# A change to a kernel

A Trainium2 kernel in raw Bass. Each change is traced through the code before it is run; then its result is given, and at the end why.

## The inputs

From the reference program:

~~~python
D_MODEL = 1024
BATCH = 1
SEQ = 256
DEPTH = 1
DEC_BATCH = 8
DEC_SEQ = 8
PAST_LEN = 2048
PAGE_SIZE = 128
N_MEM = 256
D_A = D_MODEL // 2
CONV_A = 3
D_B = D_MODEL // 2
CONV_B = 31
N_XHEADS = 4
XHEAD_DIM = D_MODEL // 8
D_X = N_XHEADS * XHEAD_DIM
N_BRANCH = 3
D_IN = 3 * D_A + 2 * D_B + D_X + N_BRANCH * D_MODEL
N_EXPERTS = 32
TOP_K = 4
D_FF = D_MODEL
SWIGLU_LIMIT = 7.0
SWIGLU_ALPHA = 1.702
MOE_BLOCK = 128
EPS = 1e-5
kernel_name = 'hybrid_gatedconv_conformer_memxattn_moe_step'
_drawn_inputs = setup_inputs
def setup_inputs(seed: int = 0) -> dict:
    key = jax.random.key(seed)
    ks = jax.random.split(key, 40)
    D = D_MODEL
    L = DEPTH
    def nrm(k, shape, scale):
        return scale * jax.random.normal(k, shape, jnp.float32)
    return {
        'x_prompt': nrm(ks[0], (BATCH, SEQ, D), 1.0),
        'x_sample': nrm(ks[1], (DEC_BATCH, DEC_SEQ, D), 1.0),
        'mem_prompt': nrm(ks[2], (BATCH, N_MEM, D), 1.0),
        'state_conv_a': nrm(ks[3], (L, DEC_BATCH, CONV_A - 1, D_A), 1.0),
        'state_conv_b': nrm(ks[4], (L, DEC_BATCH, CONV_B - 1, D_B), 0.5),
        'cache_mem_k': nrm(ks[5], (L, DEC_BATCH, N_MEM, N_XHEADS, XHEAD_DIM), 1.0),
        'cache_mem_v': nrm(ks[6], (L, DEC_BATCH, N_MEM, N_XHEADS, XHEAD_DIM), 1.0),
        'norm_mix': 1.0 + nrm(ks[7], (L, D), 0.02),
        'w_in': nrm(ks[8], (L, D, D_IN), D ** -0.5),
        'w_conv_a': nrm(ks[9], (L, CONV_A, D_A), CONV_A ** -0.5),
        'w_out_a': nrm(ks[10], (L, D_A, D), D_A ** -0.5),
        'w_conv_b': nrm(ks[11], (L, CONV_B, D_B), CONV_B ** -0.5),
        'b_conv_b': nrm(ks[12], (L, D_B), 0.02),
        'ln_conv_b_g': 1.0 + nrm(ks[13], (L, D_B), 0.02),
        'ln_conv_b_b': nrm(ks[14], (L, D_B), 0.02),
        'w_out_b': nrm(ks[15], (L, D_B, D), D_B ** -0.5),
        'norm_mem': 1.0 + nrm(ks[16], (L, D), 0.02),
        'w_mem_kv': nrm(ks[17], (L, D, 2 * D_X), D ** -0.5),
        'w_out_x': nrm(ks[18], (L, D_X, D), D_X ** -0.5),
        'w_o': nrm(ks[19], (L, D, D), D ** -0.5),
        'norm_ffn': 1.0 + nrm(ks[20], (L, D), 0.02),
        'w_router': nrm(ks[21], (L, D, N_EXPERTS), D ** -0.5),
        'b_router': nrm(ks[22], (L, N_EXPERTS), 0.01),
        'w_gu': nrm(ks[23], (L, N_EXPERTS, D, 2 * D_FF), D ** -0.5),
        'b_gu': nrm(ks[24], (L, N_EXPERTS, 2 * D_FF), 0.01),
        'w_dn': nrm(ks[25], (L, N_EXPERTS, D_FF, D), D_FF ** -0.5),
        'b_dn': nrm(ks[26], (L, N_EXPERTS, D), 0.01),
        'norm_final': 1.0 + nrm(ks[27], (D,), 0.02),
    }
def setup_inputs(seed=0):
    import zlib
    import numpy as np
    out = dict(_drawn_inputs(seed))
    spreads = {}
    factors = {'ln_conv_b_b': 2.735,
     'norm_mem': 2.854,
     'b_router': 3.011,
     'b_gu': 8.0,
     'b_dn': 8.0,
     'norm_final': 9.64,
     'ln_conv_b_g': 2.717}
    for name, (base, spread) in spreads.items():
        noise = np.random.default_rng([zlib.crc32(name.encode()), seed]).standard_normal(out[name].shape)
        drawn = base * np.exp(spread * noise) if base else spread * noise
        out[name] = __import__('jax').numpy.asarray(drawn.astype(out[name].dtype))
    for name, factor in factors.items():
        out[name] = (out[name] * factor).astype(out[name].dtype)
    return out
~~~

## The kernel

This version passes the check below. Parts that the changes do not touch are left out, as marked.

~~~python
import concourse.bass as bass
from concourse import mybir
from contextlib import ExitStack
F32 = mybir.dt.float32
I32 = mybir.dt.int32
U32 = mybir.dt.uint32
ALU = mybir.AluOpType
ACT = mybir.ActivationFunctionType
AX = mybir.AxisListType
P = 128
D = 1024
KT = D // P
SEQ = 256
NS, LS = 8, 8
T = SEQ + NS * LS
TT = 3
ROWS = [P, P, T - 2 * P]
CH = 512
CT = CH // P
CA, CB = 3, 31
HEADS, HD = 4, 128
MEM = 256
NE, TOPK = 32, 4
# ... lines 24 to 30 left out
PADA, PADB = CA - 1, CB - 1
EXTA = PADA + SEQ + NS * (PADA + LS)
EXTB = PADB + SEQ + NS * (PADB + LS)
CHUNKS = ["val", "gate", "c", "h", "k", "v", "q", "b",
# ... lines 35 to 41 left out
STREAM = [(0, c) for c in range(4)]
# ... lines 43 to 45 left out
AT = {ec: m for m, ec in enumerate(STREAM)}
# ... lines 47 to 67 left out
def program(nc, a, o, ctx):
    def sb(name, shape, dt=F32):
        return ctx.enter_context(nc.sbuf_tensor(name, shape, dt))
    def sem(name):
        return ctx.enter_context(nc.semaphore(name))
    ring = sb("ring", [P, SLOTS, 4096])
    X = sb("X", [P, TT, D])
    XN = sb("XN", [P, TT, D])
    arena = sb("arena", [P, 19872])
    PS = ctx.enter_context(nc.psum_tensor("PS", [P, 8, 512], F32))
    def view(at, *dims):
        n = 1
        for d in dims:
            n *= d
        v = arena[:, at:at + n]
        names = "abcdef"[:len(dims)]
        if len(dims) > 1:
            v = v.rearrange(f"p ({' '.join(names)}) -> p {' '.join(names)}",
                            **{names[i]: dims[i] for i in range(1, len(dims))})
        return v
    hT = view(0, KT, T)
    extB = view(2560, CT, EXTB)
    convB = view(4920, CT, T)
    extA = view(6200, CT, EXTA)
    convA = view(7552, CT, T)
    QW = T + 24
    qT = view(8832, HEADS, QW)
    stA = view(8832, CH)
    rowsW = view(8832 + 512, CH)
    merged = view(10208, KT, T)
    memx = view(10208, 2, D)
# ... lines 99 to 104 stand in the diff
    junk = view(16864, D)
    pT = view(17888, 2, 2, MEM)
    stB = view(17888, 2, CH)
    newB = view(17888, CT, NS * PADB)
    newA = view(17888 + CT * NS * PADB, CT, NS * PADA)
    tmp = view(18912, 2, T)
    tmp2 = view(19552, T)
    xnf = XN[:, :, :].rearrange("p a b -> p (a b)")
    oT = xnf[:, 0:HEADS * T].rearrange("p (h t) -> p h t", h=HEADS)
    kTs = xnf[:, HEADS * T:HEADS * T + D].rearrange("p (h m) -> p h m", h=HEADS)
    xf = X[:, :, :].rearrange("p a b -> p (a b)")
# ... lines 116 to 135 left out
    gsel = view(9860, TT, TOPK)
    gden = view(9872, TT)
    gates = view(9876, TT, TOPK)
    GD = view(9888, TT, NE)
    hits = view(9984, TOPK, NE)
    rowdest = view(10112, NE)
    gbuf = view(10208, 2, 512)
    ubuf = view(11232, 2, 512)
    TG = [view(12256 + NE * i, NE).bitcast(I32) for i in range(2)]
    ZI = [view(12320 + 2 * NE * i, 2, NE).bitcast(I32) for i in range(2)]
    h2T = view(12768, 2, KT, P)
# ... lines 147 to 153 stand in the diff
    actT = view(13792, 2, 4, P)
    XG = view(15328, D)
    Zs = view(16352, 2, 512)
    bias = view(17376, D)
    nffnB = view(18400, D)
    normfin = view(18400, D)
    final = XN
    ident = sb("ident", [P, P])
    ones = sb("ones", [P, P])
    onesC = sb("onesC", [P, P])
    before = sb("before", [P, P])
    iota_e = sb("iota_e", [P, NE])
    iota_r = sb("iota_r", [P, NE])
    iota_s = sb("iota_s", [P, WIN])
# ... lines 168 to 174 stand in the diff
    ss = sb("ss", [P, 8])
    rstd = sb("rstd", [P, 8])
    eps = sb("eps", [P, 1])
    mx = sb("mx", [P, 12, 2])
    sm = sb("sm", [P, 12, 2])
    WB, WA, BB, LG, LB = 0, CB, CB + CA, CB + CA + 1, CB + CA + 2
    def zA(ct=slice(None)):
        return extA[:, ct, PADA + SEQ:EXTA].rearrange("p c (s l) -> p c s l", s=NS) if isinstance(ct, slice) \
            else extA[:, ct, PADA + SEQ:EXTA].rearrange("p (s l) -> p s l", s=NS)
    def zB(ct=slice(None)):
# ... lines 185 to 191 stand in the diff
    x_normed, mem_normed = sem("x_normed"), sem("mem_normed")
    xt_done, xt_read, mt_done, mt_read = sem("xt_done"), sem("xt_read"), sem("mt_done"), sem("mt_read")
    st_in_done, st_in_read = sem("st_in_done"), sem("st_in_read")
    z_done, z_read, pool_mul = sem("z_done"), sem("z_read"), sem("pool_mul")
    kv_done, kv_read, kt_done, kt_read = sem("kv_done"), sem("kv_read"), sem("kt_done"), sem("kt_read")
    so_packed, so_done, so_read = sem("so_packed"), sem("so_done"), sem("so_read")
    dve_chain, act_chain = sem("dve_chain"), sem("act_chain")
    convb_done, conva_done = sem("convb_done"), sem("conva_done")
    mean_done, centred, squared, var_done, ln_std, ln_scaled, branchB = (
        sem(s) for s in ("mean_done", "centred", "squared", "var_done", "ln_std", "ln_scaled", "branchB"))
    sc_done, mx_ready, exp_done, p_ready = sem("sc_done"), sem("mx_ready"), sem("exp_done"), sem("p_ready")
    pt_done, pt_read, o_done, o_read = sem("pt_done"), sem("pt_read"), sem("o_done"), sem("o_read")
    kts_done, kts_read = sem("kts_done"), sem("kts_read")
    y_done, gated, merged_ready, wo_done, x2_ready = (
        sem(s) for s in ("y_done", "gated", "merged_ready", "wo_done", "x2_ready"))
    ffn_sq, ffn_normed, ht_done, ht_read, logits_done = (
        sem(s) for s in ("ffn_sq", "ffn_normed", "ht_done", "ht_read", "logits_done"))
    top_ready, exp4, masks_ready, pos_done, cnt_done, cnt_ready = (
        sem(s) for s in ("top_ready", "exp4", "masks_ready", "pos_done", "cnt_done", "cnt_ready"))
    nffn_in, bias_in, h_out = (sem(s) for s in ("nffn_in", "bias_in", "h_out"))
    gates_ready, summed = (sem(s) for s in ("gates_ready", "summed"))
    bdn_in, dense_ready, gt_done, gt_ready, bd_done, bd_added = (
        sem(s) for s in ("bdn_in", "dense_ready", "gt_done", "gt_ready", "bd_done", "bd_added"))
    yr_in = [sem(f"yr_in{i}") for i in range(TOPK)]
    fin_in, fin_out = sem("fin_in"), sem("fin_out")
    def expert_sems(tag):
        names = ("chunk_used", "gathered", "xt_turned", "xT_ready", "gu_done", "g_ready", "gu_read", "sig_done",
                 "prod", "act_ready", "ta_done", "actT_ready", "dn_done", "zs_ready", "scattered",
                 "shifted", "listed", "table_done", "tg_ready", "dest_ready", "moved", "zi_ready")
        return {s: sem(tag + s) for s in names}
    over_loaded = [sem(f"over_loaded{i}") for i in range(RING)]
    main, over = expert_sems(""), expert_sems("over_")
    over_back = sem("over_back")
# ... lines 225 to 231 stand in the diff
    wdn = a["w_dn"][0].rearrange("e (t p) n -> e p t n", p=P)
    ck = a["cache_mem_k"][0].rearrange("s (p m) h d -> p s (m h d)", p=P)
    cv = a["cache_mem_v"][0].rearrange("s (p m) h d -> p s (m h d)", p=P)
    x_p = a["x_prompt"][0].rearrange("(t p) d -> p t d", p=P)
    x_s = a["x_sample"].rearrange("s l d -> (s l) d")
    def slot(n, k):
        return ring[:, slot_of(n), :].rearrange("p (k n) -> p k n", k=k)
    def moe_ring(m, k):
        s = moe_slot(m)
        v = ring[:, s, :] if s < SLOTS else ring_low[:, s - SLOTS, :]
        return v.rearrange("p (k n) -> p k n", k=k)
# ... lines 243 to 245 left out
    def turn_half(tt, half):
        if tt < 2:
            return PS[:, (6, 0)[tt] + half, :].rearrange("p (k t) -> p k t", k=4)
        return PS[:, 2 + half, 0:256].rearrange("p (k t) -> p k t", k=4)
    def moe_loaded(m):
        s = moe_slot(m)
        return loaded[s] if s < SLOTS else low_in[s - SLOTS]
# ... lines 253 to 264 stand in the diff
                sp.wait_ge(*used_up[CHUNKS[n - SLOTS]])
            if name in ZCOL:
                sp.dma_start(slot(n, KT), w_in[:, :, ZCOL[name]:ZCOL[name] + 512]).then_inc(loaded[slot_of(n)], 16)
            elif name in ("k", "v"):
                c = 512 * (name == "v")
                sp.dma_start(slot(n, KT), w_kv[:, :, c:c + 512]).then_inc(loaded[slot_of(n)], 16)
            elif name[0] == "o":
                w = a["w_out_" + name[1].lower()][0].rearrange("(t p) n -> p t n", p=P)
                sp.dma_start(slot(n, 4), w).then_inc(loaded[slot_of(n)], 16)
            elif name[0] == "s":
# ... lines 275 to 281 left out
        used_up = {name: (z_done, 4 * (i + 1)) for i, name in enumerate(("val", "gate", "c", "h", "q", "b"))}
        used_up |= {"k": (kv_done, 2), "v": (kv_done, 4), "s0": (o_done, HEADS + 2), "s1": (o_done, HEADS + 4),
                    "s2": (o_done, HEADS + 6), "s3": (o_done, HEADS + 8), "wo0": (wo_done, 3), "wo1": (wo_done, 3)}
        for i, b in enumerate("ABX"):
# ... lines 286 to 291 stand in the diff
                    sp.dma_start(o[name][0, 0].rearrange("(t p) h d -> p t (h d)", p=P), kvn[:, :, i, :]) \
                        .then_inc(outs, 16)
                sp.wait_ge(so_read, 5)
                for i in range(2):
                    sp.dma_start(o["new_b_sample"][0, 4 * i:4 * i + 4].rearrange("s r c -> (s r) c"),
                                 outB[0:4 * PADB, i, :]).then_inc(outs, 16)
                sp.dma_start(o["new_b_prompt"][0, 0], outBp[0:PADB, :]).then_inc(outs, 16)
                sp.dma_start(o["new_a_sample"][0].rearrange("s r c -> (s r) c"), outA[0:NS * PADA, :]) \
                    .then_inc(outs, 16)
                sp.dma_start(o["new_a_prompt"][0, 0], outAp[0:PADA, :]).then_inc(outs, 16)
                sp.wait_ge(outs, 16 * 7)
                sp.dma_start(X[:, 0:2, :], x_p).then_inc(x_again, 16)
                sp.dma_start(X[0:ROWS[2], 2, :], x_s).then_inc(x_again, 16)
# ... lines 305 to 312 left out
        for m in range(RING):
            if m < SLOTS:
                sp.wait_ge(*used_up[CHUNKS[NMIX - SLOTS + m]])
# ... lines 316 to 321 left out
        for w in range(1, WINDOWS):
            with sp.If(most > WIN * w):
                for m in range(NCH):
                    if m >= RING:
                        free(over, w - 1, m - RING)
                    elif w == 1:
# ... lines 328 to 334 left out
                sp.nop()
            sp.nop()
        for m in range(RING, NCH):
# ... lines 338 to 353 stand in the diff
        nc.gpsimd.memset(before[:], 1.0)
        nc.gpsimd.memset(eps[:], EPS)
        nc.gpsimd.memset(onesC[:], 1.0 / CH)
        nc.gpsimd.memset(ones[:], 1.0).then_inc(consts, 1)
        pool.wait_ge(consts, 1)
        nc.gpsimd.affine_select(out=ident[:], in_=ident[:], compare_op=ALU.not_equal, fill=1.0, base=0,
                                pattern=[[-1, P]], channel_multiplier=1).then_inc(consts, 1)
# ... lines 361 to 367 left out
        nc.gpsimd.iota(worth[:, :, :, 1], [[2 * P, TT], [-2 * T, TOPK]], base=2 * T * (TOPK - 1) - SKIP,
                       channel_multiplier=2, allow_small_or_imprecise_dtypes=True).then_inc(consts, 1)
        nc.gpsimd.memset(extA[:, :, 0:PADA], 0.0)
        nc.gpsimd.memset(extB[:, :, 0:PADB], 0.0).then_inc(consts, 1)
# ... lines 372 to 377 left out
        for ct in range(CT):
            product(4 + ct, extB[:, ct, PADB:PADB + SEQ], zB(ct)[:, :, PADB:], ct)
        for ct in range(CT):
# ... lines 381 to 384 left out
        nc.gpsimd.tensor_copy(newA[:].rearrange("p c (s r) -> p c s r", s=NS), zA()[:, :, :, LS:]).then_inc(so_packed, 1)
        for ct in range(CT):
            pool.wait_ge(conva_done, ct + 1)
            product(20 + ct, convA[:, ct, 0:SEQ], convA[:, ct, SEQ:T].rearrange("p (s l) -> p s l", s=NS), 8 + ct)
        def gather(sems, v, e):
            if 32 * v + e:
                pool.wait_ge(sems["xt_turned"], NE * v + e)
            nc.gpsimd.indirect_dma_start(
                out=XG[:], out_offset=None, in_=h_rows,
                in_offset=bass.IndirectOffsetOnAxis(ap=TG[int(sems is over)][:, e:e + 1], axis=0),
                bounds_check=T - 1, oob_is_err=False).then_inc(sems["gathered"], 16)
        def scatter(sems, v, e):
            pool.wait_ge(sems["zs_ready"], NE * v + e + 1)
            for b in range(2):
                nc.gpsimd.indirect_dma_start(
                    out=y_half, out_offset=bass.IndirectOffsetOnAxis(ap=ZI[int(sems is over)][:, b, e:e + 1], axis=0),
                    in_=Zs[:, b, :], in_offset=None,
                    bounds_check=2 * TOPK * T - 1, oob_is_err=False).then_inc(sems["scattered"], 16)
# ... lines 403 to 414 left out
        pool.wait_ge(h_out, 48)
# ... lines 416 to 419 left out
                window(over, w - 1)
                pool.nop()
            pool.nop()
# ... lines 423 to 463 stand in the diff
            zj[0] += 1
            act.wait_ge(z_done, j + 1)
            return j, PS[:, j % 2, 0:T]
        def split(dst_p, dst_s, z):
            nc.scalar.activation(dst_p, z[:, 0:SEQ], ACT.Copy)
            return nc.scalar.activation(dst_s, z[:, SEQ:T].rearrange("p (s l) -> p s l", s=NS), ACT.Copy)
        def to_tmp(func, free_at=None):
            j, z = z_tile()
            if free_at is not None:
                act.wait_ge(*free_at)
            nc.scalar.activation(tmp[:, j % 2, :], z, func).then_inc(z_read, 1)
# ... lines 475 to 480 stand in the diff
            j, z = z_tile()
            split(extA[:, ct, PADA:PADA + SEQ], zA(ct)[:, :, PADA:], z).then_inc(z_read, 1)
        for ct in range(CT):
            to_tmp(ACT.Copy, (pool_mul, 4 + ct - 1))
        for i in range(4):
            act.wait_ge(kv_done, i + 1)
            nc.scalar.activation(kvn[:, i % 2, i // 2, :], PS[:, 4 + i, :], ACT.Copy).then_inc(kv_read, 1)
        for i in range(2):
# ... lines 489 to 495 stand in the diff
            nc.scalar.activation(dst[0:n, :], PS[0:n, 6 + i % 2, :], ACT.Copy).then_inc(so_read, 1)
        for h in range(HEADS):
            j, z = z_tile()
            nc.scalar.activation(qT[:, h, 0:T], z, ACT.Copy).then_inc(z_read, 1)
        for ct in range(CT):
            to_tmp(ACT.Copy, (pool_mul, 8 + max(ct - 1, 0)))
        act.wait_ge(centred, 1)
        nc.scalar.activation(sq[:], convB[:], ACT.Square).then_inc(squared, 1)
        SC = float(HD) ** -0.5
        def exps(i, units, psum, dst):
            for u in range(units):
                last = nc.scalar.activation(dst[:, u, :], psum[:, u * MEM:(u + 1) * MEM], ACT.Exp,
                                            bias=mx[:, i, u:u + 1], scale=SC, accum_out=sm[:, i, u:u + 1])
# ... lines 509 to 513 left out
        nc.scalar.activation(rs[:], PS[:, 3, 0:T], ACT.Sqrt, bias=eps[:]).then_inc(ln_std, 1)
# ... lines 515 to 521 left out
        for ct in range(CT):
            nc.scalar.activation(convB[:, ct, :], convB[:, ct, :], ACT.Silu, bias=CW[:, ct, LB:LB + 1],
                                 scale=CW[:, ct, LG:LG + 1]).then_inc(branchB, 1)
# ... lines 525 to 528 left out
        def keys_t(s):
            act.wait_ge(kts_done, s + 1)
            act.wait_ge(sc_done, HEADS + s)
            nc.scalar.activation(kTs[:].rearrange("p h m -> p (h m)"), PS[:, 4:6, :].rearrange("p a b -> p (a b)"),
                                 ACT.Copy).then_inc(kts_read, 1)
# ... lines 534 to 558 left out
        act.dma_start(nffnB[:], a["norm_ffn"].partition_broadcast(P)).then_inc(nffn_in, 16)
        for g in range(2):
            act.dma_start(bias[32 * g:32 * g + 32, :], a["b_gu"][0][:, g * D:(g + 1) * D]).then_inc(bias_in, 16)
        def keep_rows(tt):
            rows = h_rows[tt * P:tt * P + ROWS[tt], :]
            act.dma_start(rows, XN[0:ROWS[tt], tt, :]).then_inc(h_out, 16)
        def norm(tt):
# ... lines 566 to 568 left out
            nc.scalar.activation(ss[0:r, tt:tt + 1], ss[0:r, tt:tt + 1], ACT.Sqrt, bias=eps[0:r, :],
                                 scale=1.0 / D).then_inc(ffn_sq, 1)
        def turned(tt):
            r = ROWS[tt]
            act.wait_ge(ht_done, 2 * tt + 2)
            nc.scalar.activation(h2T[:, tt % 2, 4:8, 0:r], turn_half(tt, 1), ACT.Copy).then_inc(ht_read, 1)
# ... lines 575 to 586 left out
        for tt in range(TT):
            r = ROWS[tt]
            act.wait_ge(top_ready, tt + 1)
            nc.scalar.activation(EX[0:r, tt, :], L[0:r, tt, :], ACT.Exp, bias=ss[0:r, 4 + tt:5 + tt]).then_inc(exp4, 1)
        def move_tokens(sems, v, e):
            act.wait_ge(sems["xt_turned"], NE * v + e + 1)
            nc.scalar.activation(xT[:].rearrange("p k t -> p (k t)"), PS[:, 6:8, :].rearrange("p a b -> p (a b)"),
                                 ACT.Copy).then_inc(sems["xT_ready"], 1)
        def move_out(sems, v, e):
# ... lines 596 to 598 left out
            nc.scalar.activation(Zs[:], PS[:, 4:6, :], ACT.Copy).then_inc(sems["zs_ready"], 1)
        def window(sems, v):
            move_tokens(sems, v, 0)
            for e in range(NE):
                act.wait_ge(sems["g_ready"], NE * v + e + 1)
# ... lines 604 to 609 stand in the diff
                nc.scalar.activation(actT[:].rearrange("p b j t -> p b (j t)"), PS[:, 6:8, :], ACT.Copy) \
                    .then_inc(sems["actT_ready"], 1)
            move_out(sems, v, NE - 1)
        act.wait_ge(cnt_ready, 1)
        most = act.value_load(maxi[0:1, 0:1], min_val=0, max_val=T)
        for w in range(1, WINDOWS):
            with act.If(most > WIN * w):
                window(over, w - 1)
                act.wait_ge(over["gathered"], 16 * NE * w)
                act.wait_ge(over["scattered"], 32 * NE * w)
# ... lines 620 to 634 stand in the diff
        chain = [0]
        def tick(ins):
            chain[0] += 1
            ins.then_inc(dve_chain, 1)
            return chain[0]
        def link(ins):
# ... lines 641 to 660 stand in the diff
        dve.wait_ge(st_in_done, 2)
        nc.vector.tensor_copy(zA()[:, :, :, 0:PADA],
                              PS[:, 4, 0:CT * NS * PADA].rearrange("p (c s r) -> p c s r", c=CT, s=NS)) \
            .then_inc(st_in_read, 1)
        for i in range(2):
            dve.wait_ge(st_in_done, 3 + i)
            nc.vector.tensor_copy(zB()[:, :, 4 * i:4 * i + 4, 0:PADB],
                                  PS[:, 5 + i, 0:CT * 4 * PADB].rearrange("p (c s r) -> p c s r", c=CT, s=4)) \
                .then_inc(st_in_read, 1)
        link(nc.vector.memset(qT[:, :, T:QW], 0.0))
        dve.wait_ge(consts, 3)
        dve.wait_ge(st_in_read, 4)
        def conv(width, ext, zs, out, w0, pad, ct, bias_col, done):
            prev = None
            out_s = out[:, ct, SEQ:T].rearrange("p (s l) -> p s l", s=NS)
            for t in range(width):
                wt = CW[:, ct, w0 + t:w0 + t + 1]
                for dst, src in ((out[:, ct, 0:SEQ], ext[:, ct, t:t + SEQ]), (out_s, zs[:, :, t:t + LS])):
                    if t >= 1:
                        dve.wait_ge(dve_chain, chain[0] - 1)
                    if t == 0:
                        if bias_col is None:
                            ins = nc.vector.tensor_scalar(dst, src, wt, None, ALU.mult)
                        else:
                            ins = nc.vector.tensor_scalar(dst, src, wt, bias_col, ALU.mult, ALU.add)
                    else:
                        ins = nc.vector.scalar_tensor_tensor(dst, src, wt, dst, ALU.mult, ALU.add)
                    tick(ins)
            dve.wait_ge(dve_chain, chain[0])
            dve.sem_inc(done, 1)
        for ct in range(CT):
            dve.wait_ge(pool_mul, ct + 1)
            conv(CB, extB, zB(ct), convB, WB, PADB, ct, CW[:, ct, BB:BB + 1], convb_done)
        for ct in range(CT):
# ... lines 695 to 697 left out
        for ct in range(CT):
            last = nc.vector.tensor_tensor(convB[:, ct, :], convB[:, ct, :], PS[:, 2, 0:T], ALU.subtract)
        last.then_inc(centred, 1)
        SC = float(HD) ** -0.5
        def maxima(i, units, psum):
            dve.wait_ge(sc_done, i + 1)
            link(nc.vector.tensor_reduce(mx[:, i, 0:units], psum, AX.X, ALU.max))
            nc.vector.tensor_scalar(mx[:, i, 0:units], mx[:, i, 0:units], -SC, None, ALU.mult).then_inc(mx_ready, 1)
# ... lines 706 to 718 left out
        for ct in range(CT):
# ... lines 720 to 724 left out
        def gate_tile(g):
# ... lines 726 to 731 left out
            else:
                if g > 8:
                    dve.wait_ge(merged_ready, g - 8)
                nc.vector.tensor_tensor(tmp2[:], PS[:, 2 + g % 2, 0:T], tmp[:, g % 2, :], ALU.mult).then_inc(gated, 1)
# ... lines 736 to 752 left out
        dve.wait_ge(x_again, 32)
        def add_x(tt):
            r = ROWS[tt]
            dve.wait_ge(wo_done, tt + 1)
            if tt < 2:
                x = X[:, tt, :].rearrange("p (a b) -> p a b", a=2)
                nc.vector.tensor_tensor(x, PS[:, 2 * tt:2 * tt + 2, :], x, ALU.add).then_inc(x2_ready, 1)
            else:
                for h in range(2):
                    x = X[0:r, tt, h * 512:(h + 1) * 512]
                    last = nc.vector.tensor_tensor(x, PS[64 * h:64 * h + r, 4, :], x, ALU.add)
# ... lines 764 to 770 stand in the diff
                k0, k1 = i * KT // parts, (i + 1) * KT // parts
                nc.vector.scalar_tensor_tensor(
                    XN[0:r, tt, :].rearrange("p (k q) -> p k q", k=KT)[:, k0:k1, :],
                    X[0:r, tt, :].rearrange("p (q k) -> p k q", k=KT)[:, k0:k1, :], rstd[0:r, tt:tt + 1],
                    nffnB[0:r, :].rearrange("p (q k) -> p k q", k=KT)[:, k0:k1, :],
                    ALU.mult, ALU.mult).then_inc(ffn_normed, 1)
        def turned(tt):
            r = ROWS[tt]
# ... lines 779 to 812 left out
        def tables(sems, v):
            i = int(sems is over)
# ... lines 815 to 842 left out
        for tt in range(TT):
# ... lines 844 to 853 left out
        last.then_inc(dense_ready, 1)
        def window(sems, v):
            for e in range(NE):
                n = NE * v + e + 1
                dve.wait_ge(sems["gu_done"], n)
                nc.vector.tensor_scalar(gbuf[:], PS[:, 0:2, :], LIMIT, None, ALU.min).then_inc(sems["g_ready"], 1)
                nc.vector.tensor_scalar(ubuf[:], PS[:, 2:4, :], LIMIT, -LIMIT, ALU.min, ALU.max) \
                    .then_inc(sems["gu_read"], 1)
                dve.wait_ge(sems["gu_read"], n)
# ... lines 863 to 866 left out
                nc.vector.tensor_tensor(ubuf[:], ubuf[:], sbuf[:], ALU.mult).then_inc(sems["act_ready"], 1)
# ... lines 868 to 881 left out
        window(main, 0)
        def add_bias(tt):
            r = ROWS[tt]
            dve.wait_ge(bd_done, tt + 1)
            for h in range(2):
                x = X[0:r, tt, h * 512:(h + 1) * 512]
# ... lines 888 to 900 stand in the diff
                if r:
# ... lines 902 to 913 stand in the diff
    def _(pe):
        mm = nc.tensor.matmul
        def tr(out, in_):
# ... lines 917 to 952 stand in the diff
            return CHUNKS.index(name)
        zj = [0]
        def z_tile(n, m):
# ... lines 956 to 959 left out
            w = slot(n, KT)
            for k in range(KT):
                last = mm(PS[:, j % 2, 0:T], w[:, k, m * P:(m + 1) * P], hT[:, k, :], start=k == 0, stop=k == KT - 1)
            last.then_inc(z_done, 1)
            return last
        def z_chunk(name):
            n = chunk(name)
# ... lines 967 to 974 stand in the diff
            n = chunk(name)
            arrive(n)
            w = slot(n, KT)
            for mt in range(2):
                for k in range(KT):
                    last = mm(PS[:, 4 + 2 * i + mt, :], memT[:, k, mt * P:(mt + 1) * P], w[:, k, :],
                              start=k == 0, stop=k == KT - 1)
                last.then_inc(kv_done, 1)
        pe.wait_ge(kv_read, 2)
        for h in range(HEADS):
            for mt in range(2):
# ... lines 986 to 1003 left out
        pe.wait_ge(convb_done, CT)
        for ct in range(CT):
# ... lines 1006 to 1015 left out
        for ct in range(CT):
# ... lines 1017 to 1075 left out
        def gate_tile(g):
# ... lines 1077 to 1084 left out
            if g == 8:
                pe.wait_ge(branchB, CT)
            if g == 16:
                pe.wait_ge(o_read, HEADS + NS)
# ... lines 1089 to 1114 left out
        def out_proj(tt, ks):
            r = ROWS[tt]
            for k in ks:
                w = slot(chunk(f"wo{k // 4}"), 4)
                for half in range(2):
                    dst = PS[:, 2 * tt + half, :] if tt < 2 else PS[64 * half:64 * half + r, 4, :]
# ... lines 1121 to 1141 left out
        def positions(tt):
# ... lines 1143 to 1149 left out
            mm(out, before[0:r, 0:r], M[0:r, tt, :], start=False, stop=True).then_inc(pos_done, 1)
# ... lines 1151 to 1165 left out
        out_proj(0, range(KT)).then_inc(wo_done, 1)
        out_proj(1, range(KT)).then_inc(wo_done, 1)
# ... lines 1168 to 1171 left out
        out_proj(2, range(4, KT)).then_inc(wo_done, 1)
# ... lines 1173 to 1178 left out
        for tt in range(TT):
# ... lines 1180 to 1182 left out
        for tt in range(TT):
            last = table_part(main, 0, tt)
        last.then_inc(main["table_done"], 1)
        move_dest(main, 0)
        def turn_tokens(sems, v, e):
            pe.wait_ge(sems["gathered"], 16 * (NE * v + e + 1))
            if NE * v + max(e - 1, 0):
                pe.wait_ge(sems["actT_ready"], NE * v + max(e - 1, 0))
# ... lines 1191 to 1222 left out
            last.then_inc(sems["ta_done"], 1)
# ... lines 1224 to 1236 left out
        def await_chunk(sems, v, m):
            if sems is main:
# ... lines 1239 to 1241 left out
        def either(e, stage, sems, v):
            if sems is not main:
                stage(sems, v, e, 2)
                return
            count = pe.value_load(cnti[0:1, e:e + 1], min_val=0, max_val=T)
            with pe.If(count > BLK):
# ... lines 1248 to 1253 stand in the diff
                n = NE * v + e
                pe.wait_ge(sems["xT_ready"], n + 1)
                if n:
                    pe.wait_ge(sems["gu_read"], n)
# ... lines 1258 to 1270 stand in the diff
        pe.wait_ge(cnt_ready, 1)
        most = pe.value_load(maxi[0:1, 0:1], min_val=0, max_val=T)
        for w in range(1, WINDOWS):
            with pe.If(most > WIN * w):
# ... lines 1275 to 1277 left out
                move_dest(over, w - 1)
                window(over, w - 1)
                pe.wait_ge(over_back, 16 * RING * w)
# ... lines 1281 to 1300 stand in the diff
        "norm_final"]
_OUTS = [("y_prompt", (1, SEQ, D)), ("y_sample", (NS, LS, D)), ("new_a_prompt", (1, 1, PADA, CH)),
         ("new_b_prompt", (1, 1, PADB, CH)), ("new_k", (1, 1, MEM, HEADS, HD)), ("new_v", (1, 1, MEM, HEADS, HD)),
         ("new_a_sample", (1, NS, PADA, CH)), ("new_b_sample", (1, NS, PADB, CH))]
def kernel(**inputs):
# ... lines 1306 to 1310 left out
    arrays, ins, outs = {}, {}, {}
    for name in _INS:
        x = _np.ascontiguousarray(inputs[name])
        arrays[f"in_{name}"] = x
        ins[name] = nc.dram_tensor(f"in_{name}", x.shape, _mybir.dt.from_np(x.dtype), kind="ExternalInput").ap()
    for name, shape in _OUTS:
        outs[name] = nc.dram_tensor(f"out_{name}", shape, _mybir.dt.float32, kind="ExternalOutput").ap()
# ... lines 1318 to 1320 left out
~~~

## The check

Each version is built for the chip and then run in the instruction-level simulator with its race detector on. The run must end, and the outputs must be finite and agree with the reference within bounds. A version can fail by a data race, a semaphore race, a deadlock, NaN or inf, wrong values, a read of memory that it has not written, or a refusal by the build. The simulator fills memory that was never written with NaN and refuses most reads of bytes that still belong to an earlier tile.

## Change 1, to the kernel above

~~~diff
--- before.py
+++ after.py
@@ -99,6 +99,7 @@
     sq = view(10208, CT, T)
     rs = view(10208 + CT * T, T)
     memT = view(12768, KT, MEM)
+    nmixB = view(12768, D)
     probs = view(12768, KT, MEM)
     kvn = view(14816, 2, 2, 512)
     kT = view(16864, HEADS, MEM)
@@ -147,7 +148,7 @@
     slots = view(14816, TT, TOPK, P)
     entries = view(16352, TT, TOPK, 2, NE)
     junk2 = view(8192, D)
-    GT = view(10208, T)
+    GT = XN[:, 1, 0:T]
     gpick = view(12768, TT, TOPK, NE)
     picks = view(19424, TT, TOPK, NE)
     sbuf = view(12768, 2, 512)
@@ -168,7 +169,6 @@
     worth = sb("worth", [P, TT, TOPK, 2])
     skip = sb("skip", [P, 1])
     CW = sb("CW", [P, CT, CA + CB + 3])
-    nmix = sb("nmix", [P, KT])
     nmem = sb("nmem", [P, KT])
     wr = sb("wr", [P, KT, NE])
     br = sb("br", [1, NE])
@@ -185,7 +185,9 @@
         return extB[:, ct, PADB + SEQ:EXTB].rearrange("p c (s l) -> p c s l", s=NS) if isinstance(ct, slice) \
             else extB[:, ct, PADB + SEQ:EXTB].rearrange("p (s l) -> p s l", s=NS)
     loaded = [sem(f"loaded{i}") for i in range(SLOTS)]
-    x_in, mem_in, small_in, state_in, x_again = (sem(s) for s in ("x_in", "mem_in", "small_in", "state_in", "x_again"))
+    x_rows = [sem(f"x_rows{tt}") for tt in range(TT)]
+    nmix_in, mem_in, small_in, state_in, x_again = (
+        sem(s) for s in ("nmix_in", "mem_in", "small_in", "state_in", "x_again"))
     low_in = [sem(f"low_in{i}") for i in range(RING - SLOTS)]
     keys_in = [sem(f"keys_in{i}") for i in range(4)]
     outs, consts = sem("outs"), sem("consts")
@@ -225,7 +227,7 @@
     h_rows = nc.dram_tensor("h_rows", (T, D), F32, kind="Internal").ap()
     y_rows = nc.dram_tensor("y_rows", (TOPK * T, D), F32, kind="Internal").ap()
     y_half = y_rows.rearrange("r (h c) -> (r h) c", h=2)
-    w_in = a["w_in"][0].rearrange("(p k) n -> p k n", p=P)
+    w_in = a["w_in"][0].rearrange("(k p) n -> p k n", p=P)
     w_kv = a["w_mem_kv"][0].rearrange("(p k) n -> p k n", p=P)
     w_o = a["w_o"][0].rearrange("(t p) n -> p t n", p=P)
     wgu = a["w_gu"][0].rearrange("e (p k) n -> e p k n", p=P)
@@ -253,12 +255,14 @@
     def yr(r):
         m = AT[(NE - 1, r)]
         return moe_ring(m, 4)[:, 0:TT, :]
-    bdn = moe_ring(AT[(NE - 1, 1)], 4)[:, TT, :]
+    bdn = XN[:, 0, :]
     block = ctx.enter_context(nc.Block())
     @block.sync
     def _(sp):
-        sp.dma_start(X[:, 0:2, :], x_p).then_inc(x_in, 16)
-        sp.dma_start(X[0:ROWS[2], 2, :], x_s).then_inc(x_in, 16)
+        for tt in range(2):
+            sp.dma_start(X[:, tt, :], x_p[:, tt, :]).then_inc(x_rows[tt], 16)
+        sp.dma_start(X[0:ROWS[2], 2, :], x_s).then_inc(x_rows[2], 16)
+        sp.dma_start(nmixB[:], a["norm_mix"].partition_broadcast(P)).then_inc(nmix_in, 16)
         def mixer_chunk(n):
             name = CHUNKS[n]
             if n >= SLOTS:
@@ -286,6 +290,8 @@
             used_up |= {f"g{b}0": (y_done, 8 * i + 4), f"g{b}1": (y_done, 8 * i + 8), f"o{b}": (y_done, 8 * i + 8)}
         for n in range(NMIX):
             mixer_chunk(n)
+            if CHUNKS[n] == "gate":
+                sp.dma_start(memx[:], a["mem_prompt"][0].rearrange("(t p) d -> p t d", p=P)).then_inc(mem_in, 16)
             if CHUNKS[n] == "gA0":
                 sp.wait_ge(kv_read, 4)
                 for i, name in enumerate(("new_k", "new_v")):
@@ -338,16 +344,18 @@
             free(main, 0, m - RING)
             expert_chunk(m).then_inc(moe_loaded(m), 16)
         sp.wait_ge(main["gu_done"], NE)
-        sp.dma_start(bdn[0:NE, :], a["b_dn"][0]).then_inc(bdn_in, 16)
         for r in range(TOPK):
             sp.wait_ge(main["scattered"], 32 * (NE - TOPK + r + 1))
             sp.dma_start(yr(r)[:, 0:2, :], y_rows[r * T:r * T + 2 * P, :].rearrange("(t p) d -> p t d", p=P)) \
                 .then_inc(yr_in[r], 16)
             sp.dma_start(yr(r)[0:ROWS[2], 2, :], y_rows[r * T + 2 * P:(r + 1) * T, :]).then_inc(yr_in[r], 16)
+        y_p = o["y_prompt"][0].rearrange("(t p) d -> p t d", p=P)
+        for tt in range(2):
+            sp.wait_ge(fin_out, tt + 1)
+            sp.dma_start(y_p[:, tt, :], final[:, tt, :]).then_inc(outs, 16)
         sp.wait_ge(fin_out, 3)
-        sp.dma_start(o["y_prompt"][0].rearrange("(t p) d -> p t d", p=P), final[:, 0:2, :]).then_inc(outs, 16)
         sp.dma_start(o["y_sample"].rearrange("s l d -> (s l) d"), final[0:ROWS[2], 2, :]).then_inc(outs, 16)
-        sp.wait_ge(outs, 16 * 9)
+        sp.wait_ge(outs, 16 * 10)
     @block.gpsimd
     def _(pool):
         nc.gpsimd.memset(ident[:], 0.0)
@@ -423,41 +431,47 @@
         window(main, 0)
     @block.scalar
     def _(act):
-        act.dma_start(memx[:], a["mem_prompt"][0].rearrange("(t p) d -> p t d", p=P)).then_inc(mem_in, 16)
-        act.dma_start(nmix[:], a["norm_mix"][0].rearrange("(p k) -> p k", p=P)).then_inc(small_in, 16)
         act.dma_start(nmem[:], a["norm_mem"][0].rearrange("(p k) -> p k", p=P)).then_inc(small_in, 16)
         act.dma_start(rowsW[0:CB, :], a["w_conv_b"][0]).then_inc(small_in, 16)
         act.dma_start(rowsW[WA:WA + CA, :], a["w_conv_a"][0]).then_inc(small_in, 16)
         act.dma_start(rowsW[BB:BB + 1, :], a["b_conv_b"]).then_inc(small_in, 16)
         act.dma_start(rowsW[LG:LG + 1, :], a["ln_conv_b_g"]).then_inc(small_in, 16)
         act.dma_start(rowsW[LB:LB + 1, :], a["ln_conv_b_b"]).then_inc(small_in, 16)
+        chain = [0]
+        def link(ins):
+            chain[0] += 1
+            ins.then_inc(act_chain, 1)
+            act.wait_ge(act_chain, chain[0])
+        act.wait_ge(consts, 1)
+        for tt in range(TT):
+            r = ROWS[tt]
+            act.wait_ge(x_rows[tt], 16)
+            link(nc.scalar.activation(junk[0:r, :], X[0:r, tt, :], ACT.Square, accum_out=ss[0:r, tt:tt + 1]))
+            nc.scalar.activation(ss[0:r, tt:tt + 1], ss[0:r, tt:tt + 1], ACT.Sqrt, bias=eps[0:r, :],
+                                 scale=1.0 / D).then_inc(ffn_sq, 1)
+        for tt in range(TT):
+            r = ROWS[tt]
+            act.wait_ge(xt_done, 2 * tt + 2)
+            nc.scalar.activation(hT[:, 4:8, tt * P:tt * P + r],
+                                 PS[:, 2 * tt + 1, 0:4 * r].rearrange("p (k t) -> p k t", k=4), ACT.Copy) \
+                .then_inc(xt_read, 1)
         act.dma_start(wr[:], a["w_router"][0].rearrange("(p k) e -> p k e", p=P)).then_inc(small_in, 16)
         act.dma_start(br[:], a["b_router"]).then_inc(small_in, 16)
         act.dma_start(stA[0:NS * PADA, :], a["state_conv_a"][0].rearrange("s r c -> (s r) c")).then_inc(state_in, 16)
         for i in range(2):
             act.dma_start(stB[0:4 * PADB, i, :],
                           a["state_conv_b"][0, 4 * i:4 * i + 4].rearrange("s r c -> (s r) c")).then_inc(state_in, 16)
-        chain = [0]
-        def link(ins):
-            chain[0] += 1
-            ins.then_inc(act_chain, 1)
-            act.wait_ge(act_chain, chain[0])
-        act.wait_ge(x_in, 32)
-        act.wait_ge(consts, 1)
-        for tt in range(TT):
-            link(nc.scalar.activation(junk[0:ROWS[tt], :], X[0:ROWS[tt], tt, :], ACT.Square,
-                                      accum_out=ss[0:ROWS[tt], tt:tt + 1]))
-        act.wait_ge(mem_in, 16)
-        for mt in range(2):
-            link(nc.scalar.activation(junk[:], memx[:, mt, :], ACT.Square, accum_out=ss[:, 3 + mt:4 + mt]))
-        for c0, c1, rows in ((0, 2, P), (2, 3, ROWS[2]), (3, 5, P)):
-            nc.scalar.activation(ss[0:rows, c0:c1], ss[0:rows, c0:c1], ACT.Sqrt, bias=eps[0:rows, :],
-                                 scale=1.0 / D).then_inc(ffn_sq, 1)
-        act.wait_ge(small_in, 16 * 9)
-        for k in range(KT):
-            act.wait_ge(mt_done, k + 1)
-            nc.scalar.activation(memT[:, k, :], PS[:, 4 + k % 4, 0:MEM], ACT.Copy, scale=nmem[:, k:k + 1]) \
-                .then_inc(mt_read, 1)
+        def mem_norm():
+            act.wait_ge(mem_in, 16)
+            for mt in range(2):
+                link(nc.scalar.activation(junk[:], memx[:, mt, :], ACT.Square, accum_out=ss[:, 3 + mt:4 + mt]))
+            nc.scalar.activation(ss[:, 3:5], ss[:, 3:5], ACT.Sqrt, bias=eps[:], scale=1.0 / D).then_inc(ffn_sq, 1)
+        def mem_turned():
+            act.wait_ge(small_in, 16 * 8)
+            for k in range(KT):
+                act.wait_ge(mt_done, k + 1)
+                nc.scalar.activation(memT[:, k, :], PS[:, 4 + k % 4, 0:MEM], ACT.Copy, scale=nmem[:, k:k + 1]) \
+                    .then_inc(mt_read, 1)
         zj = [0]
         def z_tile():
             j = zj[0]
@@ -475,6 +489,9 @@
         for ct in range(CT):
             j, z = z_tile()
             split(extB[:, ct, PADB:PADB + SEQ], zB(ct)[:, :, PADB:], z).then_inc(z_read, 1)
+            if ct == 1:
+                mem_norm()
+        mem_turned()
         for ct in range(CT):
             to_tmp(ACT.Sigmoid, (pool_mul, ct - 1) if ct >= 2 else None)
         for ct in range(CT):
@@ -489,7 +506,6 @@
             act.wait_ge(kt_done, i + 1)
             nc.scalar.activation(kT[:, 2 * i:2 * i + 2, :].rearrange("p h m -> p (h m)"), PS[:, 4 + i, :], ACT.Copy) \
                 .then_inc(kt_read, 1)
-        act.wait_ge(xt_read, 8)
         for i, (dst, n) in enumerate(((outB[:, 0], 4 * PADB), (outB[:, 1], 4 * PADB), (outBp, PADB),
                                       (outA, NS * PADA), (outAp, PADA))):
             act.wait_ge(so_done, i + 1)
@@ -604,6 +620,9 @@
                 nc.scalar.activation(sbuf[:], gbuf[:], ACT.Sigmoid, scale=ALPHA).then_inc(sems["sig_done"], 1)
                 if e + 1 < NE:
                     move_tokens(sems, v, e + 1)
+                elif sems is main:
+                    act.wait_ge(gt_done, 1)
+                    nc.scalar.activation(GT[0:NE, :], PS[0:NE, 7, 0:T], ACT.Copy).then_inc(gt_ready, 1)
                 if e >= 1:
                     move_out(sems, v, e - 1)
                 act.wait_ge(sems["ta_done"], NE * v + e + 1)
@@ -620,15 +639,16 @@
                 act.nop()
             act.nop()
         act.dma_start(normfin[:], a["norm_final"].partition_broadcast(P)).then_inc(fin_in, 16)
+        act.wait_ge(h_out, 48)
+        act.dma_start(bdn[0:NE, :], a["b_dn"][0]).then_inc(bdn_in, 16)
         window(main, 0)
-        act.wait_ge(gt_done, 1)
-        nc.scalar.activation(GT[0:NE, :], PS[0:NE, 7, 0:T], ACT.Copy).then_inc(gt_ready, 1)
+        link(nc.scalar.activation(ss[:, 7:8], eps[:], ACT.Sqrt))
         for tt in range(TT):
+            r = ROWS[tt]
             act.wait_ge(summed, (TOPK - 1) * TT + tt + 1)
-            link(nc.scalar.activation(gbuf[0:ROWS[tt]].rearrange("p a b -> p (a b)"), X[0:ROWS[tt], tt, :],
-                                      ACT.Square, accum_out=ss[0:ROWS[tt], tt:tt + 1]))
-        for c0, c1, rows in ((0, 2, P), (2, 3, ROWS[2])):
-            nc.scalar.activation(ss[0:rows, c0:c1], ss[0:rows, c0:c1], ACT.Sqrt, bias=eps[0:rows, :],
+            link(nc.scalar.activation(gbuf[0:r].rearrange("p a b -> p (a b)"), X[0:r, tt, :], ACT.Square,
+                                      accum_out=ss[0:r, tt:tt + 1]))
+            nc.scalar.activation(ss[0:r, tt:tt + 1], ss[0:r, tt:tt + 1], ACT.Sqrt, bias=eps[0:r, :],
                                  scale=1.0 / D).then_inc(ffn_sq, 1)
     @block.vector
     def _(dve):
@@ -641,20 +661,29 @@
             dve.wait_ge(dve_chain, tick(ins))
         link(nc.vector.memset(skip[0:64, :], float(SKIP)))
         link(nc.vector.memset(skip[64:128, :], float(SKIP + 1)))
-        dve.wait_ge(ffn_sq, 3)
-        for c0, c1, rows in ((0, 2, P), (2, 3, ROWS[2]), (3, 5, P)):
-            link(nc.vector.reciprocal(rstd[0:rows, c0:c1], ss[0:rows, c0:c1]))
-        for tt in range(TT):
-            nc.vector.tensor_scalar(XN[0:ROWS[tt], tt, :], X[0:ROWS[tt], tt, :], rstd[0:ROWS[tt], tt:tt + 1], None,
-                                    ALU.mult).then_inc(x_normed, 1)
+        dve.wait_ge(nmix_in, 16)
+        def norm_x(tt):
+            r = ROWS[tt]
+            dve.wait_ge(ffn_sq, tt + 1)
+            link(nc.vector.reciprocal(rstd[0:r, tt:tt + 1], ss[0:r, tt:tt + 1]))
+            nc.vector.scalar_tensor_tensor(XN[0:r, tt, :], X[0:r, tt, :], rstd[0:r, tt:tt + 1], nmixB[0:r, :],
+                                           ALU.mult, ALU.mult).then_inc(x_normed, 1)
+        def x_turned(tt):
+            r = ROWS[tt]
+            dve.wait_ge(xt_done, 2 * tt + 1)
+            nc.vector.tensor_copy(hT[:, 0:4, tt * P:tt * P + r],
+                                  PS[:, 2 * tt, 0:4 * r].rearrange("p (k t) -> p k t", k=4)).then_inc(xt_read, 1)
+        norm_x(0)
+        norm_x(1)
+        x_turned(0)
+        norm_x(2)
+        x_turned(1)
+        x_turned(2)
+        dve.wait_ge(ffn_sq, 4)
+        link(nc.vector.reciprocal(rstd[:, 3:5], ss[:, 3:5]))
         for mt in range(2):
             nc.vector.tensor_scalar(memx[:, mt, :], memx[:, mt, :], rstd[:, 3 + mt:4 + mt], None, ALU.mult) \
                 .then_inc(mem_normed, 1)
-        dve.wait_ge(small_in, 16 * 9)
-        for k in range(KT):
-            dve.wait_ge(xt_done, k + 1)
-            nc.vector.tensor_scalar(hT[:, k, :], PS[:, k % 4, 0:T], nmix[:, k:k + 1], None, ALU.mult) \
-                .then_inc(xt_read, 1)
         dve.wait_ge(st_in_done, 1)
         nc.vector.tensor_copy(CW[:], PS[:, 7, 0:CT * (LB + 1)].rearrange("p (c r) -> p c r", c=CT)) \
             .then_inc(st_in_read, 1)
@@ -764,7 +793,7 @@
                 last.then_inc(x2_ready, 1)
         def norm(tt):
             r = ROWS[tt]
-            dve.wait_ge(ffn_sq, 3 + tt + 1)
+            dve.wait_ge(ffn_sq, 4 + tt + 1)
             link(nc.vector.reciprocal(rstd[0:r, tt:tt + 1], ss[0:r, tt:tt + 1]))
             parts = 1 if tt < 2 else 2
             for i in range(parts):
@@ -888,13 +917,11 @@
                 src = PS[:, 2 * tt + h, :] if tt < 2 else PS[64 * h:64 * h + r, 6, :]
                 last = nc.vector.tensor_tensor(x, src, x, ALU.add)
             last.then_inc(bd_added, 1)
+        for tt in range(TT):
+            add_bias(tt)
+        dve.wait_ge(bd_added, TT)
         for r in range(TOPK):
             j = TOPK - 1 - r
-            if r == TOPK - 1:
-                for tt in range(TT):
-                    dve.wait_ge(summed, (r - 1) * TT + tt + 1)
-                    add_bias(tt)
-                dve.wait_ge(bd_added, TT)
             dve.wait_ge(yr_in[r], 32)
             for tt in range(TT):
                 n = ROWS[tt]
@@ -902,12 +929,11 @@
                     dve.wait_ge(summed, (r - 1) * TT + tt + 1)
                 nc.vector.scalar_tensor_tensor(X[0:n, tt, :], yr(r)[0:n, tt, :], gates[0:n, tt, j:j + 1], X[0:n, tt, :],
                                                ALU.mult, ALU.add).then_inc(summed, 1)
-        dve.wait_ge(ffn_sq, 8)
-        for c0, c1, rows in ((0, 2, P), (2, 3, ROWS[2])):
-            link(nc.vector.reciprocal(rstd[0:rows, c0:c1], ss[0:rows, c0:c1]))
         dve.wait_ge(fin_in, 16)
         for tt in range(TT):
             r = ROWS[tt]
+            dve.wait_ge(ffn_sq, 7 + tt + 1)
+            link(nc.vector.reciprocal(rstd[0:r, tt:tt + 1], ss[0:r, tt:tt + 1]))
             nc.vector.scalar_tensor_tensor(final[0:r, tt, :], X[0:r, tt, :], rstd[0:r, tt:tt + 1], normfin[0:r, :],
                                            ALU.mult, ALU.mult).then_inc(fin_out, 1)
     @block.tensor
@@ -917,36 +943,38 @@
             n = in_.shape[0]
             return nc.tensor.transpose(out, in_, ident[0:n, 0:n])
         pe.wait_ge(consts, 3)
-        pe.wait_ge(x_normed, 3)
-        for k in range(KT):
-            if k >= 4:
-                pe.wait_ge(xt_read, k - 3)
-            for tt in range(TT):
-                r = ROWS[tt]
-                last = tr(PS[:, k % 4, tt * P:tt * P + r], XN[0:r, tt, k:D:KT])
-            last.then_inc(xt_done, 1)
-        pe.wait_ge(mem_normed, 2)
-        for k in range(KT):
-            if k >= 4:
-                pe.wait_ge(mt_read, k - 3)
-            for mt in range(2):
-                last = tr(PS[:, 4 + k % 4, mt * P:(mt + 1) * P], memx[:, mt, k:D:KT])
-            last.then_inc(mt_done, 1)
-        pe.wait_ge(small_in, 16 * 9)
-        pe.wait_ge(state_in, 16 * 3)
-        pe.wait_ge(mt_read, KT)
-        for ct in range(CT):
-            last = tr(PS[:, 7, ct * (LB + 1):(ct + 1) * (LB + 1)], rowsW[0:LB + 1, ct * P:(ct + 1) * P])
-        last.then_inc(st_in_done, 1)
-        for ct in range(CT):
-            n = NS * PADA
-            last = tr(PS[:, 4, ct * n:(ct + 1) * n], stA[0:n, ct * P:(ct + 1) * P])
-        last.then_inc(st_in_done, 1)
-        for i in range(2):
+        for tt in range(TT):
+            r = ROWS[tt]
+            pe.wait_ge(x_normed, tt + 1)
+            for k in range(KT):
+                c = (k % 4) * r
+                last = tr(PS[:, 2 * tt + k // 4, c:c + r], XN[0:r, tt, k * P:(k + 1) * P])
+                if k % 4 == 3:
+                    last.then_inc(xt_done, 1)
+        def turn_memory():
+            pe.wait_ge(mem_normed, 2)
+            for k in range(KT):
+                if k >= 4:
+                    pe.wait_ge(mt_read, k - 3)
+                for mt in range(2):
+                    last = tr(PS[:, 4 + k % 4, mt * P:(mt + 1) * P], memx[:, mt, k:D:KT])
+                last.then_inc(mt_done, 1)
+        def turn_states():
+            pe.wait_ge(small_in, 16 * 8)
+            pe.wait_ge(state_in, 16 * 3)
+            pe.wait_ge(mt_read, KT)
             for ct in range(CT):
-                n = 4 * PADB
-                last = tr(PS[:, 5 + i, ct * n:(ct + 1) * n], stB[0:n, i, ct * P:(ct + 1) * P])
+                last = tr(PS[:, 7, ct * (LB + 1):(ct + 1) * (LB + 1)], rowsW[0:LB + 1, ct * P:(ct + 1) * P])
             last.then_inc(st_in_done, 1)
+            for ct in range(CT):
+                n = NS * PADA
+                last = tr(PS[:, 4, ct * n:(ct + 1) * n], stA[0:n, ct * P:(ct + 1) * P])
+            last.then_inc(st_in_done, 1)
+            for i in range(2):
+                for ct in range(CT):
+                    n = 4 * PADB
+                    last = tr(PS[:, 5 + i, ct * n:(ct + 1) * n], stB[0:n, i, ct * P:(ct + 1) * P])
+                last.then_inc(st_in_done, 1)
         def arrive(n):
             pe.wait_ge(loaded[slot_of(n)], arrived(n))
         def chunk(name):
@@ -967,8 +995,11 @@
             arrive(n)
             for m in range(4):
                 z_tile(n, m)
-        pe.wait_ge(xt_read, KT)
-        for name in ("val", "gate", "c", "h"):
+        pe.wait_ge(xt_read, 2 * TT)
+        z_chunk("val")
+        turn_memory()
+        turn_states()
+        for name in ("gate", "c", "h"):
             z_chunk(name)
         pe.wait_ge(st_in_read, 4)
         for i, name in enumerate(("k", "v")):
@@ -1248,6 +1279,22 @@
                 stage(sems, v, e, 2)
             with pe.Else():
                 stage(sems, v, e, 1)
+        def turn_gates():
+            pe.wait_ge(dense_ready, 1)
+            for tt in range(TT):
+                r = ROWS[tt]
+                last = tr(PS[0:NE, 7, tt * P:tt * P + r], GD[0:r, tt, :])
+            last.then_inc(gt_done, 1)
+        def bias_sum(tt):
+            r = ROWS[tt]
+            if tt == 0:
+                pe.wait_ge(main["gu_read"], NE)
+                pe.wait_ge(gt_ready, 1)
+                pe.wait_ge(bdn_in, 16)
+            for half in range(2):
+                dst = PS[:, 2 * tt + half, :] if tt < 2 else PS[64 * half:64 * half + r, 6, :]
+                last = mm(dst, GT[0:NE, tt * P:tt * P + r], bdn[0:NE, half * 512:(half + 1) * 512], start=True, stop=True)
+            last.then_inc(bd_done, 1)
         def window(sems, v):
             turn_tokens(sems, v, 0)
             for e in range(NE):
@@ -1258,13 +1305,20 @@
                 either(e, gate_up, sems, v)
                 if e + 1 < NE:
                     turn_tokens(sems, v, e + 1)
+                elif sems is main:
+                    turn_gates()
                 if e:
                     pe.wait_ge(sems["actT_ready"], n)
                     if n > 1:
                         pe.wait_ge(sems["zs_ready"], n - 1)
                     either(e - 1, down, sems, v)
+                if sems is main and e == NE - 1:
+                    bias_sum(0)
+                    bias_sum(1)
                 turn_act(sems, v, e)
             pe.wait_ge(sems["actT_ready"], NE * (v + 1))
+            if sems is main:
+                bias_sum(2)
             pe.wait_ge(sems["zs_ready"], NE * (v + 1) - 1)
             either(NE - 1, down, sems, v)
         pe.wait_ge(bias_in, 32)
@@ -1281,20 +1335,6 @@
                 pe.nop()
             pe.nop()
         window(main, 0)
-        pe.wait_ge(main["gu_read"], NE)
-        pe.wait_ge(dense_ready, 1)
-        for tt in range(TT):
-            r = ROWS[tt]
-            last = tr(PS[0:NE, 7, tt * P:tt * P + r], GD[0:r, tt, :])
-        last.then_inc(gt_done, 1)
-        pe.wait_ge(gt_ready, 1)
-        pe.wait_ge(bdn_in, 16)
-        for tt in range(TT):
-            r = ROWS[tt]
-            for half in range(2):
-                dst = PS[:, 2 * tt + half, :] if tt < 2 else PS[64 * half:64 * half + r, 6, :]
-                last = mm(dst, GT[0:NE, tt * P:tt * P + r], bdn[0:NE, half * 512:(half + 1) * 512], start=True, stop=True)
-            last.then_inc(bd_done, 1)
 _INS = ["x_prompt", "x_sample", "mem_prompt", "state_conv_a", "state_conv_b", "cache_mem_k", "cache_mem_v",
         "norm_mix", "w_in", "w_conv_a", "w_out_a", "w_conv_b", "b_conv_b", "ln_conv_b_g", "ln_conv_b_b", "w_out_b",
         "norm_mem", "w_mem_kv", "w_out_x", "w_o", "norm_ffn", "w_router", "b_router", "w_gu", "b_gu", "w_dn", "b_dn",
~~~

### Trace

1. Hunks, in order.
 - Views: `nmixB` at arena 12768..13792, `GT` moves to `XN[:, 1, 0:T]`, `nmix` is removed.
 - Semaphores: `x_in` becomes `x_rows[0..2]` plus `nmix_in`.
 - `w_in` is rearranged as `(k p)`; `bdn` becomes `XN[:, 0, :]`.
 - sp: three X loads, `nmixB`, `memx` after chunk "gate"; the `b_dn` load leaves; y output per tile; last wait `16 * 10`.
 - act: x norms, hT halves, `mem_norm`, `mem_turned`; `xt_read, 8` wait removed; the GT copy moves into `window` at the last expert; `b_dn` DMA; final norm per tile.
 - dve: `norm_x`, `x_turned`, memory norm after them, `ffn_sq` counts, `add_bias` before the sums.
 - pe: x transposes into banks 0..5, `turn_memory` and `turn_states` after "val", `turn_gates` and `bias_sum` inside `window`.

2. Contraction order. The transpose takes `XN[0:r, tt, k * P:(k + 1) * P]`, so hT[p, k, t] is feature 128k+p. The weights load as `"(k p) n -> p k n"`, also 128k+p. `w_kv` stays `(p k)` with `memx[:, mt, k:D:KT]`. Norm weights now multiply along the free axis by `nmixB`, loaded with the same broadcast form as `norm_ffn`, which has the same (1, D) shape. Values agree.

3. X front end, counts. tt=0: act waits `x_rows[0]` 16, squares, link, Sqrt, `ffn_sq` 1. dve `norm_x(0)` waits 1 and raises `x_normed` to 1. pe writes bank 0 (k 0..3, 512 columns) and bank 1, `xt_done` 1 and 2. dve copies bank 0 at 1, act bank 1 at 2. tt=2: r=64, banks 4 and 5, 256 columns, `xt_done` 5 and 6. Each bank has one writer pass and one reader, and the reader waits for that pass's `xt_done`, so no two engines meet unordered in a bank. "val" reuses banks 0 and 1 after `pe.wait_ge(xt_read, 2 * TT)` = 6, which needs all three dve and all three act copies.

4. Does `nmixB` (12768..13792) meet `memT` (12768..14816)? `memT` is written after `mt_done`, which pe raises after `mem_normed` and after `x_normed` 3; the latter is raised by the last reader of `nmixB`. Ordered.

5. Can the memory path deadlock? sp issues `memx` right after chunk 1, with only the ring-slot condition `n >= SLOTS` ahead. pe runs four val tiles, then waits `mem_normed` 2. act enters `mem_norm` after val tile 1, raises `ffn_sq` to 4 without needing pe, and continues with tiles 2 and 3. dve waits 4 after `x_turned(2)`. act then runs `mem_turned`, matched by pe's `mt_read, k - 3`. `small_in`: nmem, five rows, wr, br make 8, as waited. `turn_states` waits `mt_read` 8 before overwriting banks 4..7. No cycle.

6. Removed `act.wait_ge(xt_read, 8)` before the `outB`/`outA` writes. Where these views lie is left out. If over X or XN, act has already waited `xt_done` 6, which follows pe's reads of XN and dve's reads of X. Closed for both.

7. `ffn_sq` totals: 3 + 1 = 4 in the front end, three more for the ffn norm (waits 5, 6, 7), then 8, 9, 10 at the end; the waits `4 + tt + 1` and `7 + tt + 1` fit. `outs`: 7 earlier plus 3 gives 10.

8. XN reuse. `b_dn` lands in `XN[0:32, 0, :]` after `act.wait_ge(h_out, 48)`, so the row stores have read XN; pe's reads are covered by act's `ht_done` waits in `turned`, whose calls are left out. `final` writes XN only after dve has waited `bd_done` 3 in `add_bias`, behind the last matmul on GT and bdn. Sums start after `bd_added` 3. Closed on the printed lines.

9. Last expert, `window(main, 0)`, e=31, n=31. Which banks does pe reuse?
 - At e=30 pe ends with `turn_act(30)`, which raises `ta_done` to 31; act then runs `nc.scalar.activation(actT[:]..., PS[:, 6:8, :], ACT.Copy)` and raises `actT_ready` to 31.
 - At e=31 pe waits `xT_ready` 32 and `gu_read` 31, runs `gate_up(31)`, then `turn_gates`, whose only wait is `dense_ready` 1, and transposes into `PS[0:NE, 7, ...]`.
 - The wait `pe.wait_ge(sems["actT_ready"], n)` with n=31 stands after `turn_gates`.

10. Is act's copy of expert 30 ordered before that write some other way? `xT_ready` 32 comes from `move_tokens(31)`, which act issues in iteration 30 ahead of its wait on `ta_done` 31 and of the copy. `gu_read` 31 comes from dve before the product of expert 30. `dense_ready` precedes the whole window. `gu_done` 32 is pe's own.
 Act's next signal to pe after the copy would follow `g_ready` 32, which needs `gate_up(31)` first. Chunk arrival for `gate_up(31)` depends on earlier chunks' use; its exact lines, and the body of `gate_up`, are left out. `gate_up`'s results go to banks 0..3, and nothing printed gives it a need for `actT_ready`.

11. Compare the block this replaces in the slot. For e=5, `turn_tokens(6)` writes banks 6 and 7 and first waits `actT_ready` at `NE * v + max(e - 1, 0)` = 5, which is the copy of expert 4. The same place at e=31 would need 31. `turn_gates` carries no such line. In the earlier placement, after `window`, pe had already waited `actT_ready` 32. So a PSUM write by pe and a read by act share bank 7, partitions 0..31, with no order between them. The Trainium skill's page on PSUM says engines must be guarded by bank × quadrant, and that the hardware neither arbitrates nor stalls. `gate_up(31)` probably takes longer than the copy, but duration gives no order.

12. Remaining places. The GT copy: act waits `gt_done` 1; pe waits `gt_ready` in `bias_sum(0)` before `turn_act(31)` overwrites bank 7. `bias_sum(0)` and `(1)` use banks 0..3 after `gu_read` 32. `bias_sum(2)` uses bank 6 after `actT_ready` 32. Down projections use banks 4 and 5. act's wait on `gt_done` sits after pe's `gate_up(31)`, with nothing of act's needed in between, so no cycle. Prewarming `ss[:, 7:8]` writes a column no printed line reads.

13. Weighing. The front end is consistently ordered and counted. The one uncovered access is `turn_gates` into bank 7 against act's `actT` copy of expert 30: no printed wait orders the two. A wait inside the unseen `gate_up` could close it, but its need is not apparent. The forecast is a data race on PSUM.

Verdict before the run: it fails with a data race (chance of passing: 24 in 100).

### Result

The version failed with a data race.

~~~text
PsumBankConflict: PSUM bank conflict (core 0): PE WRITE(PS) and the earlier Activation READ(PS) both use PSUM bank 7, partitions 0-31, and nothing orders them: the earlier instruction is Activation instruction #284 and engine PE is only synchronized with Activation instructions through #282.
Prior Instruction I-3705 : ACT Activation wait:S[ta_done]>=31 out=[dt.float32@arena_set+13792:[[19872, 128], [1, 1024]]] in=[dt.float32@PS_set+3072:[[4096, 128], [1, 1024]], 0, 1, 0] func=ActivationFunctionType.Copy  update:S[actT_ready]++1
Current Instruction I-22260 :  PE Matmult wait:S[dense_ready]>=1 out=[dt.float32@PS_set+3584:[[4096, 32], [1, 128]]] in=[dt.float32@ident_set:[[128, 128], [1, 128]], dt.float32@arena_set+9888:[[19872, 128], [1, 32]]] start_tensor_calc=True stop_tensor_calc=True is_transpose=True tile_size=(128, 32) tile_position=(0, 0) 
~~~

## Trying a fix

Step 11 found this fault. The write is the first transpose of `turn_gates`, waiting only for `dense_ready` 1; the read is the `actT` copy that waits `ta_done` 31 and raises `actT_ready` to 31. The repair is to supply `actT_ready` at NE - 1 ahead of the transposes into bank 7.

~~~diff
--- before.py
+++ after.py
@@ -1282,4 +1282,5 @@
         def turn_gates():
             pe.wait_ge(dense_ready, 1)
+            pe.wait_ge(main["actT_ready"], NE - 1)
             for tt in range(TT):
                 r = ROWS[tt]
~~~

The wait for 31 is met by act's copy of expert 30, whose `ta_done` 31 pe raised before expert 31 began, so it closes the bank 7 race without a cycle. That copy also follows `xT_ready` 32, so both earlier reads of banks 6 and 7 are covered. No semaphore total changes. The remaining risk is a second fault hidden behind the first, in `bias_sum`, the XN views or the per-tile ending, where left-out lines leave some orders unseen. Chance of passing: 77 in 100.

The patched version passed the check.

The run confirms that the added wait orders the two accesses and that no second fault showed in the check; the patched version was not run on a chip. The patch cures the fault, and adds no more order than bank 7 needs: only the unordered overlap goes, and the change is kept whole. Calling `turn_gates()` after `pe.wait_ge(sems["actT_ready"], n)` in `window` would give the same order. The forecast's doubt about `bias_sum` and the XN views did not come true.

## Why change 1 failed

The deciding rule is on the Trainium skill's PSUM page: two engines on one bank and quadrant need a semaphore, since the hardware does not arbitrate. Before the change the gate transposes followed `window`, where pe had already waited for the last `actT_ready`, `NE * (v + 1)`. An overlap on a chip would raise PSUM_COLLISION and could corrupt the read (not run).

The trace in hindsight. The forecast reached the real cause; steps 9 to 11 decided it. The result settles the open doubt of steps 10 and 13: no wait in the unseen body of `gate_up` orders the pair. Step 6 rested on left-out view positions, step 8 on left-out calls of `turned`, and step 11 guessed that `gate_up(31)` outlasts the copy. No second fault was named, and none showed. The patched version's pass in the simulator agrees with the closures of steps 3 to 8 and 12 but settles nothing about a chip.

To carry over. When work that ran after a loop is moved into its last iteration in place of a call, list the waits which that call made on the shared PSUM bank, and check that each order they gave still holds before the moved work's first write, by a wait of its own or by one that already stands ahead of it.
